# A change to a kernel

A Trainium2 kernel in raw Bass. Each change is traced through the code before it is run; then its result is given, and at the end why.

## The inputs

From the reference program:

~~~python
D_MODEL = 1024
BATCH = 1
SEQ = 2048
DEPTH = 2
DEC_BATCH = 8
DEC_SEQ = 4
PAST_LEN = 4096
PAGE_SIZE = 128
N_MIXERS = 2
N_A = (DEPTH + 1) // 2
N_B = DEPTH // 2
D_PLE = 256
EPS = 1e-6
D_RNN = D_MODEL
N_LRU_BLOCKS = 8
LRU_BLOCK = D_RNN // N_LRU_BLOCKS
CONV_W = 4
LRU_C = 8.0
HEAD_DIM = 64
N_HEADS = D_MODEL // HEAD_DIM
N_KV = N_HEADS // 4
GROUP = N_HEADS // N_KV
Q_W = N_HEADS * HEAD_DIM
KV_W = N_KV * HEAD_DIM
D_ATT = Q_W
WINDOW = 128
BLOCK = 128
ALIBI_MAX = 8.0
NEG_INF = -1e30
kernel_name = 'hybrid_rglru_swa_sink_decoder_step'
_drawn_inputs = setup_inputs
def setup_inputs(seed: int = 0) -> dict:
    key = jax.random.key(seed)
    ks = jax.random.split(key, 26)
    def nrm(k, shape, scale):
        return jax.random.normal(k, shape, jnp.float32) * scale
    a0 = jax.random.uniform(ks[20], (N_A, D_RNN), jnp.float32, 0.9, 0.999)
    s0 = a0 ** (1.0 / LRU_C)
    return {
        'x_prompt': nrm(ks[0], (BATCH, SEQ, D_MODEL), 1.0),
        'x_sample': nrm(ks[1], (DEC_BATCH, DEC_SEQ, D_MODEL), 1.0),
        'p_prompt': nrm(ks[2], (DEPTH, BATCH, SEQ, D_PLE), 1.0),
        'p_sample': nrm(ks[3], (DEPTH, DEC_BATCH, DEC_SEQ, D_PLE), 1.0),
        'state_lru_h': nrm(ks[4], (N_A, DEC_BATCH, D_RNN), 0.5),
        'state_conv': nrm(ks[5], (N_A, DEC_BATCH, CONV_W - 1, D_RNN), 1.0),
        'cache_k': nrm(ks[6], (N_B, DEC_BATCH, WINDOW, N_KV, HEAD_DIM), 1.0),
        'cache_v': nrm(ks[7], (N_B, DEC_BATCH, WINDOW, N_KV, HEAD_DIM), 1.0),
        'norm_g': 1.0 + nrm(ks[8], (DEPTH, D_MODEL), 0.02),
        'final_norm_g': 1.0 + nrm(ks[9], (D_MODEL,), 0.02),
        'ple_norm_g': 1.0 + nrm(ks[10], (DEPTH, D_MODEL), 0.02),
        'w_ple_gate': nrm(ks[11], (DEPTH, D_MODEL, D_MODEL), D_MODEL ** -0.5),
        'w_ple_proj': nrm(ks[12], (DEPTH, D_PLE, D_MODEL), D_PLE ** -0.5),
        'w_in_a': nrm(ks[13], (N_A, D_MODEL, 2 * D_RNN), D_MODEL ** -0.5),
        'conv_w_a': nrm(ks[14], (N_A, CONV_W, D_RNN), CONV_W ** -0.5),
        'conv_b_a': nrm(ks[15], (N_A, D_RNN), 0.01),
        'w_rgate': nrm(ks[16], (N_A, N_LRU_BLOCKS, LRU_BLOCK, LRU_BLOCK), LRU_BLOCK ** -0.5),
        'b_rgate': nrm(ks[17], (N_A, D_RNN), 0.01),
        'w_igate': nrm(ks[18], (N_A, N_LRU_BLOCKS, LRU_BLOCK, LRU_BLOCK), LRU_BLOCK ** -0.5),
        'b_igate': nrm(ks[19], (N_A, D_RNN), 0.01),
        'lru_lambda': jnp.log(s0) - jnp.log1p(-s0),
        'w_out_a': nrm(ks[21], (N_A, D_RNN, D_MODEL), D_RNN ** -0.5),
        'w_in_b': nrm(ks[22], (N_B, D_MODEL, Q_W + 2 * KV_W + D_ATT), D_MODEL ** -0.5),
        'sinks': nrm(ks[23], (N_B, N_HEADS), 0.5),
        'w_out_b': nrm(ks[24], (N_B, D_ATT, D_MODEL), D_ATT ** -0.5),
    }
def setup_inputs(seed=0):
    import zlib
    import numpy as np
    out = dict(_drawn_inputs(seed))
    spreads = {}
    factors = {'final_norm_g': 8.11, 'ple_norm_g': 29.313, 'b_rgate': 8.0, 'b_igate': 8.0, 'sinks': 7.054}
    for name, (base, spread) in spreads.items():
        noise = np.random.default_rng([zlib.crc32(name.encode()), seed]).standard_normal(out[name].shape)
        drawn = base * np.exp(spread * noise) if base else spread * noise
        out[name] = jnp.asarray(drawn.astype(out[name].dtype))
    for name, factor in factors.items():
        out[name] = (out[name] * factor).astype(out[name].dtype)
    return out
~~~

## The kernel

This version passes the check below. Parts that the changes do not touch are left out, as marked.

~~~python
from contextlib import ExitStack
import concourse.bass as bass
from concourse import mybir
F32 = mybir.dt.float32
F32R = mybir.dt.float32r
ALU = mybir.AluOpType
ACT = mybir.ActivationFunctionType
AX_X = mybir.AxisListType.X
D = 1024
KT = D // 128
SEQ = 2048
GROUPS = 4
TP = SEQ // GROUPS
NSEQ, ST = 8, 4
SG = NSEQ // GROUPS
TS = SG * ST
T = TP + TS
C = T // 2
TB = C - TS
TAPS = 4
PREV = TAPS - 1
SEG = PREV + ST
PAD = 2
FLAT = TP + PAD + SG * SEG
XBW = FLAT + PREV
S0 = TP + PAD
NH, HD, NKV = 16, 64, 4
WIN = 128
BLK = 128
NB = TP // BLK
NU = NB * NKV
SW = WIN + ST
EPS = 1e-6
MASKED = 1e33
ORDER = [("X", 0), ("X", 1), ("X", 2)]
# ... lines 36 to 40 left out
Z0 = len(ORDER)
for _m in range(KT):
    ORDER += [("Z", _m), ("P", _m)]
L1 = len(ORDER)
# ... lines 45 to 51 left out
Z1 = len(ORDER)
for _m in range(KT):
    ORDER += [("z", _m), ("p", _m)]
NBLK = len(ORDER)
AT = {b: c for c, b in enumerate(ORDER)}
RING, STAGE = 4, 2
AHEAD = RING - 1
assert NBLK % RING == 0 and NBLK % STAGE == 0
FILL = (KT - 2) * KT // NU
WHOLE = {max(0, -(-KT * (j - 1) // FILL) - 1): j for j in range(1, KT)}
RI_BEFORE = {2: 0, 3: 1}
RI_BEFORE.update({2 * n: n for n in range(2, KT)})
PAIR = []
# ... lines 65 to 71 left out
def before_in_pair(c):
    return next(p for p in range(c - 1, c - NBLK - 1, -1) if PAIR[p % NBLK] == PAIR[c])
FREE_HEAD = 4
def is_small(c):
    return ORDER[c % NBLK][0] in "Pp"
def slope(head):
    return 2.0 ** (-8.0 * (head + 1) / NH)
V_G0, V_G1, V_P0, V_P1, V_FIN = 0, 8, 16, 24, 32
V_CW, V_CB, V_BR, V_BI, V_LAM, V_SINK, V_SINKS = 40, 72, 80, 88, 96, 104, 120
NVEC = 124
N_IN0, N_FIN, N_PL0, N_IN1, N_PL1 = range(5)
NORMS = 5
DVE_CHAIN, ACT_CHAIN = 129, 8
class Stage:
    def __init__(self, nc, ctx, name, per, head=0, step=1):
        self.sem = ctx.enter_context(nc.semaphore(name))
        self.per, self.head, self.step = per, head, step
    def at(self, g, n):
        if isinstance(g, tuple):
            g, n = g[0], n + g[1] * self.per
        assert (isinstance(g, int) and g) or self.head + n > 0
        return g * (self.per * self.step) + (self.head + n) * self.step
def build(nc, A):
    ctx = ExitStack()
    with ctx:
        base = 16512
        place = [base]
        def sb_at(name, shape, dt, offset):
            return nc.alloc_sbuf_tensor_at(name, [128] + list(shape), dt, offset=offset)
        def sb(name, shape, dt=F32):
            n = 4
            for s in shape:
                n *= s
            off = place[0]
            place[0] += (n + 31) // 32 * 32
            return sb_at(name, shape, dt, off)
        H = sb("resid", [KT, T])
        a_at = place[0]
        Ahi = sb("a_hi", [KT, T], F32R)
        Alo = sb("a_lo", [KT, T], F32R)
        Bhi = sb("b_hi", [KT, T], F32R)
        Blo = sb("b_lo", [KT, T], F32R)
        Q = sb_at("q", [KT, T], F32, a_at)
        LR = sb("lru_or_o", [4, FLAT])
# ... lines 116 to 118 left out
        KS = sb_at("ks", [2, SG, SW], F32, p_at)
        KSX = sb_at("ks_swapped", [2, SG, SW], F32, p_at + 4 * 2 * SG * SW)
        VS = sb_at("vs", [SG, NKV * HD], F32, p_at + 8 * 2 * SG * SW)
        VN = sb_at("vs_new", [SG, NKV * HD], F32, p_at + 8 * 2 * SG * SW + 4 * SG * NKV * HD)
        assert 8 * 2 * SG * SW + 8 * SG * NKV * HD <= 16 * T
        WH = sb("w_hi", [RING, KT, 128], F32R)
        WL = sb("w_lo", [RING, KT, 128], F32R)
        WS = sb("w_stage", [STAGE, KT, 128])
        WRI = sb("w_ri", [2 * KT, 128])
        K = sb("k", [2, BLK + TP])
        KX = sb("k_swapped", [2, BLK + TP])
        V = sb("v", [1 + NB, NKV * HD])
        t_at = place[0]
        XB = sb("conv_in", [2, XBW])
        XC = sb("conv_out", [2, FLAT])
        TR = sb("gate_r", [FLAT])
        AA = sb("decay", [FLAT])
        TH = sb("decay_th", [FLAT])
        TI = sb("gate_i", [FLAT])
        SC = sb_at("scores", [3, 4, 2 * BLK], F32, t_at)
        PT = sb_at("probs_t", [2, 4 * BLK], F32, t_at + 12288)
        VT = sb_at("v_t", [2, T], F32, t_at)
        PS_ = sb_at("p_stage", [2, T], F32, t_at)
        XS = sb_at("x_stage", [2, T], F32, t_at + 8 * T)
        assert 16384 <= place[0] - t_at and 16 * T <= place[0] - t_at
        GH = sb("gate_half", [2, T])
        TG = sb("gate_tanh", [3, T])
        R = sb("inv_rms", [T])
        RN = sb("inv_rms_in0", [T])
        SQ = sb("square", [2, T])
        ACC = sb("square_sum", [T])
        ACCN = sb("square_sum_in0", [T])
        DIST = sb("dist", [2 * BLK])
        DIST0 = sb("dist_first", [2 * BLK])
        TBS = sb("bias_s", [2, SG * SW])
        IDN = sb("identity", [128])
        ONE = sb("ones", [128])
        VEC = sb("vec", [NVEC])
        C1 = sb("lru_c", [2, KT])
        EPT = sb("eps", [1])
        QS = sb("qs", [SG, NKV, 32])
        OS = sb("os", [KT, TS])
        HC = sb("h_carry", [KT])
        HST = sb("h_state", [KT, SG])
        HSO = sb("h_state_out", [KT, SG])
        CC = sb("conv_carry", [KT, PREV])
        CST = sb("conv_state", [KT, SG, PREV])
        CSO = sb("conv_state_out", [KT, SG, PREV])
        MX = sb("row_max", [4, 4])
        NM = sb("row_max_neg", [4, 4])
        ES = sb("sink_exp", [4, 4])
        DEN = sb("row_sum", [4, 4])
        SP = sb("softplus_tmp", [6, KT])
        assert place[0] <= nc.sbuf_usable_end, place[0]
        PSUM = ctx.enter_context(nc.psum_tensor("psum", [128, 8, 512], F32))
        def pair(p):
            return PSUM[:, 2 * p:2 * p + 2, 0:C]
        def halves(ap):
            return ap.rearrange("p (a c) -> p a c", a=2)
        def samples(ap):
            return ap.rearrange("p (s t) -> p s t", t=ST)
        def segments(ap):
            return ap.rearrange("p (s w) -> p s w", w=SEG)
        def stage(name, per, head=0, step=1):
            return Stage(nc, ctx, name, per, head, step)
# ... lines 184 to 204 left out
        lo = {o: stage(o + "_lo", KT) for o in ops}
        p_hi, p_lo = stage("p_hi_done", 2), stage("p_lo_done", 2)
        norms = ("in0", "fin", "pl0", "in1", "pl1")
        squared = {o: stage("sq_" + o, KT) for o in norms}
        added = {o: stage("add_" + o, KT - 1, head=int(o == "fin")) for o in norms}
        ms_done = stage("ms_done", NORMS)
        root_done = stage("root_done", NORMS)
        rn_ready = stage("rn_ready", 1)
        h_new = {o: stage("h_" + o, KT) for o in ("in1", "fin")}
        y_fin = stage("y_fin", KT)
        xc_done = stage("xc_done", KT)
        ri_done = stage("ri_done", KT)
        ri_read = stage("ri_read", KT)
        decay_done = stage("decay_done", KT)
# ... lines 219 to 242 left out
        def _(sp):
            def load_weights(g, j):
                if not (isinstance(g, int) and j < STAGE):
                    sp.wait_ge(w_lo.sem, w_lo.at(g, j - STAGE + 1))
                c, s = j % NBLK, j % STAGE
                if is_small(c):
                    n = KT * (ORDER[c][0] == "p") + ORDER[c][1]
                    sp.dma_start(WS[:, s, 0:2, :], A["w_small"][n]).then_inc(w_in[s].sem, 16)
                else:
                    n = sum(not is_small(x) for x in range(c))
                    sp.dma_start(WS[:, s, :, :], A["w_big"][n]).then_inc(w_in[s].sem, 16)
            def group_of(ap, g):
                if isinstance(g, int):
                    return ap[g]
                v = ap[bass.ds(g, 1)]
                if len(ap.shape) == 3:
                    return v.rearrange("a p x -> (a p) x")
                if len(ap.shape) == 4:
                    return v.rearrange("a p x y -> (a p) x y")
                return v.rearrange("a p x y z -> (a p) x y z")
            def load_x(g, k, group):
                if k >= 2 or not isinstance(g, int):
                    sp.wait_ge(lo["in0"].sem, lo["in0"].at(g, k - 1))
                sp.dma_start(XS[:, k % 2, :], group_of(A["x"], group)[:, k, :]).then_inc(x_in[k % 2].sem, 16)
            load_x(0, 0, 0)
            load_x(0, 1, 0)
            for dst, src in ((VEC[:], A["vec"]), (DIST[:], A["dist"][0]), (DIST0[:], A["dist"][1]),
                             (TBS[:], A["bias_s"]), (IDN[:], A["ident"]), (WRI[:], A["w_ri"])):
                sp.dma_start(dst, src).then_inc(consts_in.sem, 16)
            for j in range(STAGE):
                load_weights(0, j)
# ... lines 274 to 278 left out
            with sp.Fori(0, GROUPS) as g:
                for c in range(NBLK):
# ... lines 281 to 295 left out
                    if c == L1 + 3:
                        sp.wait_ge(proj_done.sem, proj_done.at(g, L1))
                        sp.dma_start(KS[:, :, :, 0:WIN], group_of(A["k_cache"], g)).then_inc(ks_in.sem, 16)
                        sp.dma_start(KSX[:, :, :, 0:WIN], group_of(A["k_cache_x"], g)).then_inc(ks_in.sem, 16)
# ... lines 300 to 337 left out
            def split_low(g, j):
                n = 2 if is_small(j) else KT
                pool.wait_ge(w_hi.sem, w_hi.at(g, j + 1))
                nc.gpsimd.tensor_tensor(WL[:, j % RING, 0:n, :], WS[:, j % STAGE, 0:n, :],
                                        WH[:, j % RING, 0:n, :].bitcast(F32), ALU.subtract).then_inc(w_lo.sem, 1)
            def add_square(g, o, k):
                acc = ACCN if o == "in0" else ACC
                slot = {"fin": 0, "in0": 1}.get(o, k % 2)
                pool.wait_ge(squared[o].sem, squared[o].at(g, k + 1))
                if k >= 2:
                    pool.wait_ge(added[o].sem, added[o].at(g, k - 1))
                nc.gpsimd.tensor_tensor(acc[:], acc[:], SQ[:, slot, :], ALU.add).then_inc(added[o].sem, 1)
            def y_value(g, o, i, t):
                pool.wait_ge(silu_done.sem, silu_done.at(g, i + 1))
                tg = TG[:, t % 3]
                if o == "y0":
                    nc.gpsimd.tensor_tensor(tg[:, 0:TP], tg[:, 0:TP], LR[:, t % 4, 0:TP], ALU.mult)
                    ins = nc.gpsimd.tensor_tensor(samples(tg[:, TP:T]), samples(tg[:, TP:T]),
                                                  segments(LR[:, t % 4, S0:])[:, :, PREV:], ALU.mult)
                else:
                    pool.wait_ge(o_read.sem, o_read.at(g, 4 * (t // 2) + NB))
                    nc.gpsimd.tensor_tensor(tg[:, 0:TP], tg[:, 0:TP], LR[:, t % 4, 0:TP], ALU.mult)
                    ins = nc.gpsimd.tensor_tensor(tg[:, TP:T], tg[:, TP:T], OS[:, t, :], ALU.mult)
                ins.then_inc(y_val[o].sem, 1)
            def y_low(g, o, t, dst_lo, dst_hi):
                pool.wait_ge(hi[o].sem, hi[o].at(g, t + 1))
                nc.gpsimd.tensor_tensor(dst_lo[:, t, :], TG[:, t % 3, :], dst_hi[:, t, :].bitcast(F32),
                                        ALU.subtract).then_inc(lo[o].sem, 1)
# ... lines 366 to 412 left out
        def _(act):
            chain = [0]
            def link(g, ins):
                chain[0] += 1
                ins.then_inc(act_chain.sem, 1)
                act.wait_ge(act_chain.sem, act_chain.at(g, chain[0]))
            def split_high(g, j):
                act.wait_ge(w_in[j % STAGE].sem, w_in[j % STAGE].at(g, j // STAGE + 1))
                if not (isinstance(g, int) and j < RING):
                    act.wait_ge(proj_done.sem, proj_done.at(g, j - RING + 1))
                n = 2 if is_small(j) else KT
                nc.scalar.activation(WH[:, j % RING, 0:n, :], WS[:, j % STAGE, 0:n, :], ACT.Copy).then_inc(w_hi.sem, 1)
            def square(g, o, k, src):
                acc = ACCN if o == "in0" else ACC
                slot = {"fin": 0, "in0": 1}.get(o, k % 2)
                back = 1 if o in ("fin", "in0") else 2
                if k > back:
                    act.wait_ge(added[o].sem, added[o].at(g, k - back))
                nc.scalar.activation(acc[:] if k == 0 else SQ[:, slot, :], src, ACT.Square).then_inc(squared[o].sem, 1)
            def scaled_high(g, o, k, dst, src, col):
                nc.scalar.activation(dst, src, ACT.Copy, scale=VEC[:, col:col + 1]).then_inc(hi[o].sem, 1)
            def x_tile(g, k):
                act.wait_ge(x_in[k % 2].sem, x_in[k % 2].at(g, k // 2 + 1))
                square(g, "in0", k, XS[:, k % 2, :])
                scaled_high(g, "in0", k, Ahi[:, k, :], XS[:, k % 2, :], V_G0 + k)
            def root(g, n, banks, dst):
                act.wait_ge(ms_done.sem, ms_done.at(g, n + 1))
                nc.scalar.activation(halves(dst), PSUM[:, banks:banks + 2, 0:C], ACT.Sqrt, scale=1.0 / D,
                                     bias=EPT[:, 0:1]).then_inc(root_done.sem, 1)
            def gate_tanh(g, c, o=None):
                t = ORDER[c][1]
                act.wait_ge(proj_free.sem, proj_free.at(g, c + 1))
                if o and t >= 3:
                    act.wait_ge(lo[o].sem, lo[o].at(g, t - 2))
                nc.scalar.activation(TG[:, t % 3 if o else t % 2, :], GH[:, t % 2, :], ACT.Tanh).then_inc(tanh_done.sem, 1)
            def gates(g, n):
                act.wait_ge(ri_done.sem, ri_done.at(g, n + 1))
                if n:
                    act.wait_ge(lru_done.sem, lru_done.at(g, n))
                hw = FLAT // 2
                two = lambda ap: ap.rearrange("p (a c) -> p a c", a=2)
                nc.scalar.activation(two(TI[:]), PSUM[:, 6:8, 0:hw], ACT.Tanh, scale=0.5,
                                     bias=VEC[:, V_BI + n:V_BI + n + 1])
                nc.scalar.activation(two(TR[:]), PSUM[:, 4:6, 0:hw], ACT.Tanh, scale=0.5,
                                     bias=VEC[:, V_BR + n:V_BR + n + 1]).then_inc(ri_read.sem, 1)
                act.wait_ge(ri_read.sem, ri_read.at(g, n + 1))
                nc.scalar.activation(TH[:], TR[:], ACT.Tanh, scale=C1[:, 1, n:n + 1], bias=C1[:, 1, n:n + 1])
                link(g, nc.scalar.activation(AA[:], TR[:], ACT.Exp, scale=C1[:, 0, n:n + 1], bias=C1[:, 0, n:n + 1]))
                nc.scalar.activation(TR[:], AA[:], ACT.Square).then_inc(decay_done.sem, 1)
            def decay_root(g, n):
                act.wait_ge(q2_done.sem, q2_done.at(g, n + 1))
                nc.scalar.activation(TR[:], TR[:], ACT.Sqrt, scale=0.25).then_inc(q2_root.sem, 1)
            def y_high(g, o, t, dst):
                act.wait_ge(y_val[o].sem, y_val[o].at(g, t + 1))
                nc.scalar.activation(dst[:, t, :], TG[:, t % 3, :], ACT.Copy).then_inc(hi[o].sem, 1)
            def exps(g, ev, sc, width):
                s = ev if ev == 0 else 1 + (ev - 1) % 3
                act.wait_ge(nm_ready.sem, nm_ready.at(g, ev + 1))
                for i in range(4):
                    nc.scalar.activation(sc[:, i, 0:width], sc[:, i, 0:width], ACT.Exp, bias=NM[:, s, i:i + 1],
                                         accum_out=DEN[:, s, i:i + 1])
                nc.scalar.activation(ES[:, s, :], ES[:, s, :], ACT.Exp).then_inc(exp_done.sem, 1)
            act.wait_ge(consts_in.sem, 6 * 16)
            act.wait_ge(dve_setup.sem, 2)
            nc.scalar.activation(SP[:, 1, :], SP[:, 0, :], ACT.Exp, scale=-1.0).then_inc(act_setup.sem, 1)
            act.wait_ge(dve_setup.sem, 3)
            act.wait_ge(memset_done.sem, 8)
            for j in range(STAGE):
                split_high(0, j)
            for k in range(KT):
                x_tile(0, k)
            for j in range(STAGE, AHEAD):
                split_high(0, j)
            root(0, N_IN0, 4, RN[:])
            with act.Fori(0, GROUPS) as g:
                chain[0] = 0
                for c in range(NBLK):
                    kind, m = ORDER[c]
                    if kind == "g":
                        continue
                    split_high(g, c + AHEAD)
                    if c and ORDER[c - 1][0] == "G":
                        y_high(g, "y0", ORDER[c - 1][1], Bhi)
                    if c == 1:
                        root(g, N_FIN, 6, R[:])
                    if c in RI_BEFORE:
                        gates(g, RI_BEFORE[c])
                        decay_root(g, RI_BEFORE[c])
                    if kind == "G":
                        gate_tanh(g, c, "y0")
                    if kind in "Oo":
                        o, V_P, dst = ("pl0", V_P0, Ahi) if kind == "O" else ("pl1", V_P1, Bhi)
                        act.wait_ge(proj_free.sem, proj_free.at(g, c + 1))
                        square(g, o, m, H[:, m, :])
                        scaled_high(g, o, m, dst[:, m, :], H[:, m, :], V_P + m)
                        if m == 6:
                            l = int(kind == "o")
                            act.wait_ge(p_in.sem, p_in.at(g, l + 1))
                            if l:
                                act.wait_ge(kv_out.sem, kv_out.at(g, 3))
                            nc.scalar.activation(Phi[:], PS_[:], ACT.Copy).then_inc(p_hi.sem, 1)
                    if c in (Z0, L1, Z1):
                        root(g, {Z0: N_PL0, L1: N_IN1, Z1: N_PL1}[c], 4, R[:])
                    if kind in "Zz":
                        gate_tanh(g, c)
                        if kind == "z":
                            if m == 0:
                                x_tile((g, 1), 0)
                            if m < KT - 1:
                                x_tile((g, 1), m + 1)
                            else:
                                root((g, 1), N_IN0, 4, RN[:])
                    if kind == "P":
                        act.wait_ge(h_new["in1"].sem, h_new["in1"].at(g, m + 1))
                        square(g, "in1", m, H[:, m, :])
                        scaled_high(g, "in1", m, Bhi[:, m, :], H[:, m, :], V_G1 + m)
                    if kind == "p":
                        act.wait_ge(h_new["fin"].sem, h_new["fin"].at(g, m + 1))
                        square(g, "fin", m, H[:, m, :])
                    if c in (Q1 + 1, Q1 + 2):
                        t = c - Q1 - 1
                        act.wait_ge(v_turned.sem, v_turned.at(g, t + 1))
                        nc.scalar.activation(V[:, 1:, t * 128:(t + 1) * 128],
                                             PSUM[:, 6 + t, :].rearrange("p (b f) -> p b f", f=128), ACT.Copy)
# ... lines 537 to 539 left out
                    if c == G1 - 1:
# ... lines 541 to 544 left out
                        exps(g, 1, SC[:, 0], 2 * BLK)
                        act.wait_ge(t_done.sem, t_done.at(g, 1))
                        nc.scalar.activation(PT[:, 0, :], PSUM[:, 6, :], ACT.Copy)
                        nc.scalar.activation(PT[0:ST, 1, :], PSUM[0:ST, 7, :], ACT.Copy).then_inc(pt_ready.sem, 1)
                        for u in range(NU):
                            kv, b = divmod(u, NB)
                            if u + 1 < NU:
                                exps(g, u + 2, SC[:, (u + 1) % 3], 2 * BLK)
                            act.wait_ge(t_done.sem, t_done.at(g, u + 2))
                            nc.scalar.activation(PT[:], PSUM[:, 6:8, :], ACT.Copy).then_inc(pt_ready.sem, 1)
                            if u in WHOLE:
                                split_high(g, G1 + WHOLE[u] + AHEAD)
                            act.wait_ge(o_done.sem, o_done.at(g, u + 2))
                            s = 2 * (kv % 2)
                            nc.scalar.activation(LR[:, s:s + 2, b * BLK:(b + 1) * BLK],
# ... lines 560 to 563 left out
                                    y_high(g, "y1", t, Ahi)
                            if u in WHOLE:
                                gate_tanh(g, G1 + WHOLE[u], "y1")
                        y_high(g, "y1", KT - 2, Ahi)
                        y_high(g, "y1", KT - 1, Ahi)
                assert chain[0] == ACT_CHAIN, chain[0]
            act.wait_ge(ms_done.sem, ms_done.at(GROUPS, N_FIN + 1))
            nc.scalar.activation(halves(R[:]), PSUM[:, 6:8, 0:C], ACT.Sqrt, scale=1.0 / D,
                                 bias=EPT[:, 0:1]).then_inc(root_done.sem, 1)
        @block.vector
        def _(dve):
            v = nc.vector
            chain = [0]
            def link(g, ins):
                chain[0] += 1
                ins.then_inc(dve_chain.sem, 1)
                dve.wait_ge(dve_chain.sem, dve_chain.at(g, chain[0]))
            def product(g, c):
                dve.wait_ge(proj_done.sem, proj_done.at(g, c + 1))
            def low(g, o, k, dst_lo, dst_hi, src, col):
                dve.wait_ge(hi[o].sem, hi[o].at(g, k + 1))
                v.scalar_tensor_tensor(dst_lo[:, k, :], src, VEC[:, col:col + 1], dst_hi[:, k, :].bitcast(F32),
                                       ALU.mult, ALU.subtract).then_inc(lo[o].sem, 1)
            def inverse(g, n, dst):
                dve.wait_ge(root_done.sem, root_done.at(g, n + 1))
                ins = v.reciprocal(dst, dst)
                if n == N_IN0:
                    ins.then_inc(rn_ready.sem, 1)
                else:
                    link(g, ins)
            def conv(g, n, p):
                xb = XB[:, n % 2, :]
                product(g, AT["X", n])
                seg = segments(xb[:, S0 + PREV:])
                if n == 0:
                    dve.wait_ge(state_in.sem, state_in.at(g, 2))
                    dve.wait_ge(rn_ready.sem, rn_ready.at(g, 1))
                v.tensor_copy(seg[:, :, 0:PREV], CST[:, n])
                v.tensor_copy(xb[:, 0:PREV], CC[:, n])
                v.tensor_tensor(xb[:, PREV:PREV + C], PSUM[:, 2 * p, 0:C], RN[:, 0:C], ALU.mult)
                v.tensor_tensor(xb[:, PREV + C:PREV + TP], PSUM[:, 2 * p + 1, 0:TB], RN[:, C:TP], ALU.mult)
                v.tensor_tensor(seg[:, :, PREV:], samples(PSUM[:, 2 * p + 1, TB:C]), samples(RN[:, TP:T]),
                                ALU.mult).then_inc(proj_free.sem, 1)
                dve.wait_ge(proj_free.sem, proj_free.at(g, AT["X", n] + 1))
                xc = XC[:, n % 2, :]
                link(g, v.tensor_scalar(xc, xb[:, 0:FLAT], VEC[:, V_CW + n:V_CW + n + 1],
                                        VEC[:, V_CB + n:V_CB + n + 1], ALU.mult, ALU.add))
                for k in range(1, TAPS):
                    w = V_CW + KT * k + n
                    ins = v.scalar_tensor_tensor(xc, xb[:, k:k + FLAT], VEC[:, w:w + 1], xc, ALU.mult, ALU.add)
                    if k < PREV:
                        link(g, ins)
                    else:
                        ins.then_inc(xc_done.sem, 1)
                v.tensor_copy(CC[:, n], xb[:, TP:TP + PREV])
                v.tensor_copy(CSO[:, n], seg[:, :, SEG - PREV:])
# ... lines 620 to 633 left out
            def half_gate(g, c, slot, r):
                product(g, c)
                v.scalar_tensor_tensor(halves(GH[:, slot, :]), pair(PAIR[c]), 0.5, halves(r), ALU.mult,
                                       ALU.mult).then_inc(proj_free.sem, 1)
            def silu(g, i):
                dve.wait_ge(tanh_done.sem, tanh_done.at(g, (i if i < KT else i + KT) + 1))
                tg = TG[:, i % KT % 3, :]
                v.scalar_tensor_tensor(tg, tg, 1.0, GH[:, i % 2, :], ALU.add, ALU.mult)\
                 .then_inc(silu_done.sem, 1)
            def embed(g, c, i, m, o):
                s = m % 2
                dve.wait_ge(tanh_done.sem, tanh_done.at(g, i + 1))
                product(g, c + 1)
                v.scalar_tensor_tensor(halves(GH[:, s, :]), halves(TG[:, s, :]), 1.0, pair(3), ALU.add,
                                       ALU.mult).then_inc(proj_free.sem, 1)
                dve.wait_ge(proj_free.sem, proj_free.at(g, c + 2))
                v.scalar_tensor_tensor(H[:, m, :], GH[:, s, :], 0.5, H[:, m, :], ALU.mult, ALU.add)\
                 .then_inc(h_new[o].sem, 1)
            def final(g, k):
                v.scalar_tensor_tensor(H[:, k, :], H[:, k, :], VEC[:, V_FIN + k:V_FIN + k + 1], R[:], ALU.mult,
                                       ALU.mult).then_inc(y_fin.sem, 1)
            def row_max(g, ev, sc, sink):
                s = ev if ev == 0 else 1 + (ev - 1) % 3
                link(g, v.tensor_reduce(MX[:, s, :], sc, AX_X, ALU.max))
                link(g, v.tensor_tensor(MX[:, s, :], MX[:, s, :], VEC[:, sink:sink + 4], ALU.max))
                v.tensor_scalar(NM[:, s, :], MX[:, s, :], -1.0, None, ALU.mult)
                v.tensor_tensor(ES[:, s, :], VEC[:, sink:sink + 4], MX[:, s, :], ALU.subtract).then_inc(nm_ready.sem, 1)
            def scores(g, u):
                kv, b = divmod(u, NB)
                sc = SC[:, u % 3]
                dve.wait_ge(s_done.sem, s_done.at(g, u + 2))
                for i in range(4):
                    ins = v.scalar_tensor_tensor(sc[:, i, :], DIST[:] if b else DIST0[:],
                                                 -slope(4 * kv + 2 * (i % 2) + i // 2),
                                                 PSUM[:, 4 + i // 2, (i % 2) * 2 * BLK:(i % 2 + 1) * 2 * BLK],
                                                 ALU.mult, ALU.add)
                ins.then_inc(s_read.sem, 1)
                dve.wait_ge(s_read.sem, s_read.at(g, u + 2))
                row_max(g, u + 1, sc, V_SINK + 4 * kv)
            def divide(g, ev, sc, width):
                s = ev if ev == 0 else 1 + (ev - 1) % 3
                dve.wait_ge(exp_done.sem, exp_done.at(g, ev + 1))
                link(g, v.tensor_tensor(DEN[:, s, :], DEN[:, s, :], ES[:, s, :], ALU.add))
                link(g, v.reciprocal(DEN[:, s, :], DEN[:, s, :]))
                for i in range(4):
                    ins = v.tensor_scalar(sc[:, i, 0:width], sc[:, i, 0:width], DEN[:, s, i:i + 1], None, ALU.mult)
                ins.then_inc(p_ready.sem, 1)
            n_set = [0]
            def setup(ins):
                n_set[0] += 1
                ins.then_inc(dve_setup.sem, 1)
                dve.wait_ge(dve_setup.sem, n_set[0])
# ... lines 686 to 705 left out
            setup(v.tensor_scalar(C1[:, 0, :], q, -4.0, None, ALU.mult))
            setup(v.tensor_scalar(C1[:, 1, :], q, 4.0, None, ALU.mult))
            for n in range(FREE_HEAD):
                v.memset(SP[:, n, :], 0.0).then_inc(proj_free.sem, 1)
            for k in range(KT):
                low(0, "in0", k, Alo, Ahi, XS[:, k % 2, :], V_G0 + k)
            inverse(0, N_IN0, RN[:])
            with dve.Fori(0, GROUPS) as g:
                chain[0] = 0
                dve.wait_ge(lo["in0"].sem, lo["in0"].at(g, KT))
                link(g, v.memset(XB[:, :, PREV + TP:PREV + S0], 0.0))
                for c in range(NBLK):
                    kind, m = ORDER[c]
# ... lines 719 to 747 left out
                    if kind in "Zz":
# ... lines 749 to 755 left out
                            for k in ((0, 1) if m == 0 else (m + 1,)):
                                if k < KT:
                                    low((g, 1), "in0", k, Alo, Ahi, XS[:, k % 2, :], V_G0 + k)
                        embed(g, c, i, m, "in1" if kind == "Z" else "fin")
                        if m == KT - 1 and kind == "Z":
                            low(g, "in1", m, Blo, Bhi, H[:, m, :], V_G1 + m)
                        if m == KT - 1 and kind == "z":
                            inverse((g, 1), N_IN0, RN[:])
                    if kind == "k":
                        if m == 0:
                            inverse(g, N_IN1, R[:])
                            dve.wait_ge(state_out.sem, state_out.at(g, 2))
                        p = PAIR[c]
                        product(g, c)
# ... lines 770 to 815 left out
                        for t in (K, KX):
                            v.tensor_copy(t[:, :, 0:BLK], t[:, :, TP:TP + BLK])
                        v.tensor_copy(V[:, 0, :], V[:, NB, :])
                        v.tensor_copy(DIST0[:], DIST[:]).then_inc(carry_done.sem, 1)
                assert chain[0] == DVE_CHAIN, chain[0]
            chain[0] = 0
            dve.wait_ge(root_done.sem, root_done.at(GROUPS, N_FIN + 1))
            link(GROUPS, v.reciprocal(R[:], R[:]))
            for k in range(KT):
                final(GROUPS, k)
        @block.tensor
        def _(pe):
            def project(g, c, hi_t, lo_t, ready, k0=0, k1=None):
                nk = 2 if is_small(c) else KT
                k1 = nk if k1 is None else k1
                if k0 == 0:
                    pe.wait_ge(w_lo.sem, w_lo.at(g, c + 1))
                    pe.wait_ge(proj_free.sem, proj_free.at(g, before_in_pair(c) + 1))
                s, p = c % RING, PAIR[c]
                for k in range(k0, k1):
                    if ready is not None:
                        pe.wait_ge(ready.sem, ready.at(g, k + 1))
                    for n, (w, x) in enumerate(((WH, hi_t), (WH, lo_t), (WL, hi_t))):
                        for a in range(2):
                            ins = nc.tensor.matmul(PSUM[:, 2 * p + a, 0:C], w[:, s, k, :], x[:, k, a * C:(a + 1) * C],
                                                   start=(k == 0 and n == 0), stop=(k == nk - 1 and n == 2))
                if k1 == nk:
                    ins.then_inc(proj_done.sem, 1)
            def mean_square(g, o, acc, roots):
                pe.wait_ge(added[o].sem, added[o].at(g, KT - 1))
                if roots is not None:
                    pe.wait_ge(root_done.sem, root_done.at(g, roots))
                for a in range(2):
                    ins = nc.tensor.matmul(PSUM[:, 4 + a, 0:C], ONE[:], acc[:, a * C:(a + 1) * C], start=True, stop=True)
                ins.then_inc(ms_done.sem, 1)
            def final_sum(g):
                pe.wait_ge(added["fin"].sem, added["fin"].at(g, 0))
                pe.wait_ge(proj_free.sem, proj_free.at(g, 0))
                for a in range(2):
                    ins = nc.tensor.matmul(PSUM[:, 6 + a, 0:C], ONE[:], ACC[:, a * C:(a + 1) * C], start=True, stop=True)
                ins.then_inc(ms_done.sem, 1)
            def static_wait():
                pe.wait_ge(memset_done.sem, 8)
            def gate_products(g, n):
                pe.wait_ge(xc_done.sem, xc_done.at(g, n + 1))
                if n == 0:
                    pe.wait_ge(root_done.sem, root_done.at(g, N_FIN + 1))
                else:
                    pe.wait_ge(ri_read.sem, ri_read.at(g, n))
                hw = FLAT // 2
                for w in range(2):
                    for a in range(2):
                        ins = nc.tensor.matmul(PSUM[:, 4 + 2 * w + a, 0:hw], WRI[:, w * KT + n, :],
                                               XC[:, n % 2, a * hw:(a + 1) * hw], start=True, stop=True)
                ins.then_inc(ri_done.sem, 1)
            def turn_values(g, t):
                pe.wait_ge(proj_free.sem, proj_free.at(g, AT["v", t] + 1))
                if t == 0:
                    pe.wait_ge(root_done.sem, root_done.at(g, N_IN1 + 1))
                for b in range(NB):
                    nc.tensor.transpose(PSUM[:, 6 + t, b * 128:(b + 1) * 128], VT[:, t, b * BLK:(b + 1) * BLK], IDN[:])
                for s in range(SG):
                    ins = nc.tensor.matmul(PSUM[0:ST, 4 + t, s * 128:(s + 1) * 128],
                                           VT[:, t, TP + s * ST:TP + (s + 1) * ST], IDN[:], start=True, stop=True)
                ins.then_inc(v_turned.sem, 1)
            def key_half(kv, par):
                return kv % 2 == par
            def unit_scores(g, u):
                kv, b = divmod(u, NB)
                pe.wait_ge(s_read.sem, s_read.at(g, u + 1))
                for j in range(2):
                    for par in range(2):
                        h0 = 64 * par
                        keys = K if key_half(kv, par) else KX
                        ins = nc.tensor.matmul(PSUM[:, 4 + par, j * 2 * BLK:(j + 1) * 2 * BLK],
                                               Q[h0:h0 + 64, 2 * kv + j, b * BLK:(b + 1) * BLK],
                                               keys[h0:h0 + 64, kv // 2, b * BLK:(b + 2) * BLK], start=True, stop=True)
                ins.then_inc(s_done.sem, 1)
            def unit_turn(g, u):
                pe.wait_ge(p_ready.sem, p_ready.at(g, u + 2))
                if u:
                    pe.wait_ge(o_read.sem, o_read.at(g, u))
                else:
                    pe.wait_ge(os_read.sem, os_read.at(g, 1))
                for h in range(2):
                    for i in range(4):
                        ins = nc.tensor.transpose(PSUM[:, 6 + h, i * BLK:(i + 1) * BLK],
                                                  SC[:, u % 3, i, h * BLK:(h + 1) * BLK], IDN[:])
                ins.then_inc(t_done.sem, 1)
            def unit_values(g, u):
                kv, b = divmod(u, NB)
                pe.wait_ge(pt_ready.sem, pt_ready.at(g, u + 2))
                static_wait()
                for par in range(2):
                    for h in range(2):
                        ins = nc.tensor.matmul(PSUM[64 * par:64 * par + 64, 6, 0:2 * BLK],
                                               V[:, b + h, kv * HD:(kv + 1) * HD],
                                               PT[:, h, 2 * par * BLK:2 * (par + 1) * BLK], start=(h == 0), stop=(h == 1))
                ins.then_inc(o_done.sem, 1)
            def sample_scores(g):
                for kv in range(NKV):
                    for s in range(SG):
                        for par in range(2):
                            h0 = 64 * par
                            keys = KS if key_half(kv, par) else KSX
                            ins = nc.tensor.matmul(PSUM[32 * kv:32 * kv + 32, 4 + par, s * SW:(s + 1) * SW],
                                                   QS[h0:h0 + 64, s, kv, :], keys[h0:h0 + 64, kv // 2, s, :],
                                                   start=True, stop=True)
                ins.then_inc(s_done.sem, 1)
            def sample_turn(g):
                pe.wait_ge(p_ready.sem, p_ready.at(g, 1))
                ss = SC[:, 2].rearrange("p a b -> p (a b)")
                for i in range(4):
                    nc.tensor.transpose(PSUM[:, 6, i * 128:(i + 1) * 128], ss[:, i * SW:i * SW + WIN], IDN[:])
                for i in range(4):
                    ins = nc.tensor.matmul(PSUM[0:ST, 7, i * 128:(i + 1) * 128], ss[:, i * SW + WIN:(i + 1) * SW],
                                           IDN[:], start=True, stop=True)
                ins.then_inc(t_done.sem, 1)
# ... lines 934 to 944 left out
                            ins = nc.tensor.matmul(o, VN[0:ST, s, kv * HD:(kv + 1) * HD], PT[0:ST, 1, cols],
                                                   start=False, stop=True)
                ins.then_inc(o_done.sem, 1)
            pe.wait_ge(consts_in.sem, 6 * 16)
            pe.wait_ge(memset_done.sem, 8)
            nc.tensor.matmul(PSUM[:, 0, 0:128], ONE[:], ONE[:], start=True, stop=True).then_inc(proj_done.sem, 1)
            mean_square(0, "in0", ACCN, None)
            with pe.Fori(0, GROUPS) as g:
                for c in range(NBLK):
                    kind, m = ORDER[c]
                    if c in RI_BEFORE:
                        gate_products(g, RI_BEFORE[c])
                    if c == G1 - 1:
                        pe.wait_ge(k_swapped.sem, k_swapped.at(g, 4))
                        pe.wait_ge(ks_in.sem, ks_in.at(g, 3))
                        pe.wait_ge(v_ready.sem, v_ready.at(g, 2))
                    if c == 1:
                        project(g, c, Ahi, Alo, None, 0, KT // 2)
                        final_sum(g)
                        project(g, c, Ahi, Alo, None, KT // 2)
                    elif kind in "XG":
                        project(g, c, Ahi, Alo, lo["in0"] if c == 0 else None)
                    elif kind in "Oo":
                        a, b, o = (Bhi, Blo, "y0") if kind == "O" else (Ahi, Alo, "y1")
                        if m == 0:
                            for k0, k1 in ((0, KT - 2), (KT - 2, KT)):
                                project(g, c, a, b, lo[o], k0, k1)
                                project(g, c + 1, a, b, None, k0, k1)
                        if m > 1:
                            project(g, c, a, b, None)
                    elif kind in "Pp":
                        if m == 0:
                            pe.wait_ge(p_lo.sem, p_lo.at(g, 1 + (kind == "p")))
                        project(g, c, Phi, Plo, None)
                    elif kind in "Zzkvq":
                        a, b, o = (Ahi, Alo, "pl0") if kind == "Z" else (Bhi, Blo, "pl1" if kind == "z" else "in1")
                        if c in (Z0, L1, Z1):
                            project(g, c, a, b, lo[o])
                            n = {Z0: N_PL0, L1: N_IN1, Z1: N_PL1}[c]
                            mean_square(g, o, ACC, n)
                        else:
                            project(g, c, a, b, None)
                        if c == Z1 + 2 * (KT - 1):
                            mean_square((g, 1), "in0", ACCN, 0)
                    if c == Q1:
                        turn_values(g, 0)
                    if c == Q1 + 1:
                        turn_values(g, 1)
                    if c == G1 - 1:
                        project(g, G1, Bhi, Blo, None, 0, KT // 2)
# ... lines 995 to 1015 left out
def kernel(**inputs):
# ... lines 1017 to 1020 left out
    def by_group(prompt, sample, extra=0):
        f = prompt.shape[-1]
        out = np.zeros((GROUPS + extra, T, f), np.float32)
        out[:GROUPS, :TP] = prompt.reshape(GROUPS, TP, f)
        out[:GROUPS, TP:] = sample.reshape(GROUPS, TS, f)
        return np.ascontiguousarray(out.reshape(-1, T, f // 128, 128).transpose(0, 3, 2, 1))
    def w_block(w, m):
        return w[:, m * 128:(m + 1) * 128].reshape(-1, 128, 128).transpose(1, 0, 2)
# ... lines 1029 to 1035 left out
    def cols(v):
        return v.reshape(KT, 128).T
# ... lines 1038 to 1083 left out
    aps = {k: nc.dram_tensor(k, v.shape, F32, kind="ExternalInput").ap() for k, v in arrays.items()}
    aps.update({k: nc.dram_tensor(k, v, F32, kind="ExternalOutput").ap() for k, v in outs.items()})
# ... lines 1086 to 1101 left out
~~~

## The check

Each version is built for the chip and then run in the instruction-level simulator with its race detector on. The run must end, and the outputs must be finite and agree with the reference within bounds. A version can fail by a data race, a semaphore race, a deadlock, NaN or inf, wrong values, a read of memory that it has not written, or a refusal by the build. The simulator fills memory that was never written with NaN and refuses most reads of bytes that still belong to an earlier tile. The race detector takes semaphore waits and drains, with what follows from them, as order. Queue order serves between TensorE's matmuls and transposes, except in the row-tile case below; on another engine it does not order a compute instruction's write after an earlier compute instruction's read, whatever the distance. It also counts as data races, when nothing orders them, two engines on one PSUM bank and 32-partition quadrant, reads included; two matmuls from different row tiles of one tiling mode into one bank and quadrant; and two Pool instructions in which different Q7 cores both read or both write the same 16 partitions, the cores being counted from each operand's start partition. A wait on an engine's compute instruction covers its earlier compute instructions. Most reads of SBUF or PSUM bytes last written under another tensor's name are refused, padding included.

## Change 1, to the kernel above

~~~diff
--- before.py
+++ after.py
@@ -81,7 +81,7 @@
 NVEC = 124
 N_IN0, N_FIN, N_PL0, N_IN1, N_PL1 = range(5)
 NORMS = 5
-DVE_CHAIN, ACT_CHAIN = 129, 8
+DVE_CHAIN, ACT_CHAIN = 130, 8
 class Stage:
     def __init__(self, nc, ctx, name, per, head=0, step=1):
         self.sem = ctx.enter_context(nc.semaphore(name))
@@ -209,7 +209,6 @@
         added = {o: stage("add_" + o, KT - 1, head=int(o == "fin")) for o in norms}
         ms_done = stage("ms_done", NORMS)
         root_done = stage("root_done", NORMS)
-        rn_ready = stage("rn_ready", 1)
         h_new = {o: stage("h_" + o, KT) for o in ("in1", "fin")}
         y_fin = stage("y_fin", KT)
         xc_done = stage("xc_done", KT)
@@ -483,7 +482,6 @@
                 x_tile(0, k)
             for j in range(STAGE, AHEAD):
                 split_high(0, j)
-            root(0, N_IN0, 4, RN[:])
             with act.Fori(0, GROUPS) as g:
                 chain[0] = 0
                 for c in range(NBLK):
@@ -493,6 +491,8 @@
                     split_high(g, c + AHEAD)
                     if c and ORDER[c - 1][0] == "G":
                         y_high(g, "y0", ORDER[c - 1][1], Bhi)
+                    if c == 0:
+                        root(g, N_IN0, 4, RN[:])
                     if c == 1:
                         root(g, N_FIN, 6, R[:])
                     if c in RI_BEFORE:
@@ -514,14 +514,12 @@
                     if c in (Z0, L1, Z1):
                         root(g, {Z0: N_PL0, L1: N_IN1, Z1: N_PL1}[c], 4, R[:])
                     if kind in "Zz":
-                        gate_tanh(g, c)
                         if kind == "z":
                             if m == 0:
                                 x_tile((g, 1), 0)
                             if m < KT - 1:
                                 x_tile((g, 1), m + 1)
-                            else:
-                                root((g, 1), N_IN0, 4, RN[:])
+                        gate_tanh(g, c)
                     if kind == "P":
                         act.wait_ge(h_new["in1"].sem, h_new["in1"].at(g, m + 1))
                         square(g, "in1", m, H[:, m, :])
@@ -567,7 +565,7 @@
                         y_high(g, "y1", KT - 2, Ahi)
                         y_high(g, "y1", KT - 1, Ahi)
                 assert chain[0] == ACT_CHAIN, chain[0]
-            act.wait_ge(ms_done.sem, ms_done.at(GROUPS, N_FIN + 1))
+            act.wait_ge(ms_done.sem, ms_done.at(GROUPS, 1))
             nc.scalar.activation(halves(R[:]), PSUM[:, 6:8, 0:C], ACT.Sqrt, scale=1.0 / D,
                                  bias=EPT[:, 0:1]).then_inc(root_done.sem, 1)
         @block.vector
@@ -586,18 +584,14 @@
                                        ALU.mult, ALU.subtract).then_inc(lo[o].sem, 1)
             def inverse(g, n, dst):
                 dve.wait_ge(root_done.sem, root_done.at(g, n + 1))
-                ins = v.reciprocal(dst, dst)
-                if n == N_IN0:
-                    ins.then_inc(rn_ready.sem, 1)
-                else:
-                    link(g, ins)
+                link(g, v.reciprocal(dst, dst))
             def conv(g, n, p):
                 xb = XB[:, n % 2, :]
                 product(g, AT["X", n])
                 seg = segments(xb[:, S0 + PREV:])
                 if n == 0:
                     dve.wait_ge(state_in.sem, state_in.at(g, 2))
-                    dve.wait_ge(rn_ready.sem, rn_ready.at(g, 1))
+                    inverse(g, N_IN0, RN[:])
                 v.tensor_copy(seg[:, :, 0:PREV], CST[:, n])
                 v.tensor_copy(xb[:, 0:PREV], CC[:, n])
                 v.tensor_tensor(xb[:, PREV:PREV + C], PSUM[:, 2 * p, 0:C], RN[:, 0:C], ALU.mult)
@@ -709,7 +703,6 @@
                 v.memset(SP[:, n, :], 0.0).then_inc(proj_free.sem, 1)
             for k in range(KT):
                 low(0, "in0", k, Alo, Ahi, XS[:, k % 2, :], V_G0 + k)
-            inverse(0, N_IN0, RN[:])
             with dve.Fori(0, GROUPS) as g:
                 chain[0] = 0
                 dve.wait_ge(lo["in0"].sem, lo["in0"].at(g, KT))
@@ -759,8 +752,6 @@
                         embed(g, c, i, m, "in1" if kind == "Z" else "fin")
                         if m == KT - 1 and kind == "Z":
                             low(g, "in1", m, Blo, Bhi, H[:, m, :], V_G1 + m)
-                        if m == KT - 1 and kind == "z":
-                            inverse((g, 1), N_IN0, RN[:])
                     if kind == "k":
                         if m == 0:
                             inverse(g, N_IN1, R[:])
@@ -819,7 +810,7 @@
                         v.tensor_copy(DIST0[:], DIST[:]).then_inc(carry_done.sem, 1)
                 assert chain[0] == DVE_CHAIN, chain[0]
             chain[0] = 0
-            dve.wait_ge(root_done.sem, root_done.at(GROUPS, N_FIN + 1))
+            dve.wait_ge(root_done.sem, root_done.at(GROUPS, 1))
             link(GROUPS, v.reciprocal(R[:], R[:]))
             for k in range(KT):
                 final(GROUPS, k)
@@ -843,7 +834,7 @@
                     ins.then_inc(proj_done.sem, 1)
             def mean_square(g, o, acc, roots):
                 pe.wait_ge(added[o].sem, added[o].at(g, KT - 1))
-                if roots is not None:
+                if roots:
                     pe.wait_ge(root_done.sem, root_done.at(g, roots))
                 for a in range(2):
                     ins = nc.tensor.matmul(PSUM[:, 4 + a, 0:C], ONE[:], acc[:, a * C:(a + 1) * C], start=True, stop=True)
@@ -948,7 +939,6 @@
             pe.wait_ge(consts_in.sem, 6 * 16)
             pe.wait_ge(memset_done.sem, 8)
             nc.tensor.matmul(PSUM[:, 0, 0:128], ONE[:], ONE[:], start=True, stop=True).then_inc(proj_done.sem, 1)
-            mean_square(0, "in0", ACCN, None)
             with pe.Fori(0, GROUPS) as g:
                 for c in range(NBLK):
                     kind, m = ORDER[c]
@@ -958,12 +948,16 @@
                         pe.wait_ge(k_swapped.sem, k_swapped.at(g, 4))
                         pe.wait_ge(ks_in.sem, ks_in.at(g, 3))
                         pe.wait_ge(v_ready.sem, v_ready.at(g, 2))
-                    if c == 1:
-                        project(g, c, Ahi, Alo, None, 0, KT // 2)
-                        final_sum(g)
-                        project(g, c, Ahi, Alo, None, KT // 2)
+                    if c < 2:
+                        ready = None if c else lo["in0"]
+                        project(g, c, Ahi, Alo, ready, 0, KT // 2)
+                        if c:
+                            final_sum(g)
+                        else:
+                            mean_square(g, "in0", ACCN, 0)
+                        project(g, c, Ahi, Alo, ready, KT // 2)
                     elif kind in "XG":
-                        project(g, c, Ahi, Alo, lo["in0"] if c == 0 else None)
+                        project(g, c, Ahi, Alo, None)
                     elif kind in "Oo":
                         a, b, o = (Bhi, Blo, "y0") if kind == "O" else (Ahi, Alo, "y1")
                         if m == 0:
@@ -978,14 +972,17 @@
                         project(g, c, Phi, Plo, None)
                     elif kind in "Zzkvq":
                         a, b, o = (Ahi, Alo, "pl0") if kind == "Z" else (Bhi, Blo, "pl1" if kind == "z" else "in1")
-                        if c in (Z0, L1, Z1):
+                        if c == L1:
+                            project(g, c, a, b, lo[o], 0, KT - 2)
+                            project(g, c + 1, a, b, None, 0, KT - 2)
+                            project(g, c, a, b, lo[o], KT - 2)
+                            mean_square(g, o, ACC, N_IN1)
+                            project(g, c + 1, a, b, None, KT - 2)
+                        elif c in (Z0, Z1):
                             project(g, c, a, b, lo[o])
-                            n = {Z0: N_PL0, L1: N_IN1, Z1: N_PL1}[c]
-                            mean_square(g, o, ACC, n)
-                        else:
+                            mean_square(g, o, ACC, {Z0: N_PL0, Z1: N_PL1}[c])
+                        elif c != L1 + 1:
                             project(g, c, a, b, None)
-                        if c == Z1 + 2 * (KT - 1):
-                            mean_square((g, 1), "in0", ACCN, 0)
                     if c == Q1:
                         turn_values(g, 0)
                     if c == Q1 + 1:
~~~

### Trace

1. The hunks in order.
- `DVE_CHAIN` goes from 129 to 130, and the semaphore `rn_ready` goes.
- ACT: the prologue `root(0, N_IN0, 4, RN[:])` goes. `root(g, N_IN0, 4, RN[:])` appears at c == 0 (banks 4 and 5, RN, `ms_done`, `root_done`). In kind "z", `gate_tanh` moves behind `x_tile`, and the root at m = 7 goes. The tail waits for `ms_done.at(GROUPS, 1)`.
- DVE: `inverse` always links. The in0 inverse moves into `conv` at n == 0. Two old calls go, and the tail waits for `root_done.at(GROUPS, 1)`.
- PE: `if roots is not None` becomes `if roots`. The in0 `mean_square` moves from the prologue and the last z into c == 0, between the halves of the projection.
- PE at L1: blocks L1 and L1+1 are interleaved, with `mean_square` (banks 4 and 5) in between.

2. Counts of `ms_done` and `root_done` (per = 5). Before, the in0 sum for the next group closed each group, so 21 had been counted after the loop and the final sum made 22, which is `at(4, 2)`. Now each trip gives in0, fin, pl0, in1, pl1. Trip 0 reaches 5, trip 1 starts with 6 = `at(1, 1)`, and trip 3 ends at 20. The tail's sum gives 21 = `at(4, 1)`. Roots run in the same order on ACT: c == 0, c == 1, Z0, L1, Z1. Indices 0 to 4 still name the same norms, and both tail waits match.

3. DVE chain. One `inverse(g, N_IN0, ...)` per trip now links, because `conv` with n == 0 runs once a trip, while the old in0 inverse never linked. 129 + 1 = 130. The link waits for the reciprocal before `conv` reads RN in `PSUM[:, 2 * p, 0:C], RN[:, 0:C]`, so the ordering that `rn_ready` gave is kept. The Trainium skill's VectorE page warns that a same-engine read after a write needs a semaphore; `link` is one.

4. Does the new c == 0 order wait in a circle? PE needs `w_lo` for block 0, `proj_free` of the earlier block in the pair, `lo["in0"]` counts 1 to 4, then `added["in0"]` count 7. All are fed from the prologue or from the preceding trip's z blocks. ACT at c == 0 first does `split_high(g, 3)`, needing `proj_done.at(g, 0)`, which stands for blocks already finished, and then waits for `ms_done`. PE sends that from the middle of block 0 without needing anything from this root. DVE waits for `proj_done` of X0 and then the root. No arrow returns to PE's first half, so no cycle forms.

5. `if roots:` drops the wait for the preceding roots, since roots = 0. Can PE overwrite banks 4 and 5 while ACT still reads them for N_PL1? On ACT that root stands at c == Z1, before `x_tile((g, 1), 0)` in the same trip, which increments `hi["in0"]`. DVE's `low` waits for that and increments `lo["in0"]`. PE's first half waits for `lo["in0"].at(g, 1)` before the sum. A wait on an ACT instruction covers earlier ones, so the root's read is ordered. Trip 0 has no earlier root.

6. After the in0 sum, who writes banks 4 and 5 next? `gate_products(g, 0)` at c == 2 waits for `root_done.at(g, 2)`, covering in0 and fin. Could X0 or X1 sit in pair 2? PAIR is left out, but in the passing code ACT's in0 root read banks 4 and 5 with no wait between it and PE's block 0, or block 1 in trip 0; either block in pair 2 would have raced there. So the open accumulation of X0 is in other banks, and a start flag in 4 and 5 does not clear its bits, by the Trainium skill's PSUM page.

7. ACCN now stays alive into block 0. Its next writer is `square` with k == 0 in z block 0 of that trip, after the PL1 root, whose `ms_done` wait covers the in0 matmuls. RN's new write at c == 0 follows the previous trip's RN readers: ACT has since waited for `proj_free` in z blocks, which DVE increments after those reads.

8. Does `x_tile` before `gate_tanh` block? At z with m, `x_tile(m + 1)` needs load m + 1, which needs `lo["in0"]` count m, meaning tile m − 1, issued by DVE at m − 2. It also needs `added["in0"]` count m, for tile m squared at m − 1. For m = 0, k = 0 and 1 need no add. For m = 6, k = 7 needs adds through tile 6. In DVE's printed part the lows stand before `embed`, which waits for tanh; so making `hi` earlier agrees with that order. SP's exact issue point is left out; the printed `load_x` waits do not name tanh.

9. L1. PE runs k 0..5 of L1 with lo waits, k 0..5 of L1+1, k 6..7 of L1, the sum, then k 6..7 of L1+1. The earlier `lo` waits cover L1+1's reads. Weights: slots L1 % 4 and (L1+1) % 4 differ; WH for L1+1 is split by ACT at L1 − 2. The refill of either slot waits for that block's `proj_done`. Increments still come as L1, then L1+1, and `elif c != L1 + 1` prevents a repeat.

10. Could PAIR[L1+1] equal PAIR[L1], making PE wait for a block it has not finished? The lines are left out. Pair 2 for L1+1 is excluded, since the old order would have written it under the root's read without a wait. Pair 3 holds P products; a pair of its own fits alternation, though this is unseen. `mean_square` needs adds and `root_done` count 3, neither depending on L1+1, and DVE's in1 inverse depends only on that sum.

11. The tail: `final_sum` waits for `proj_free.at(g, 0)`, so at GROUPS all DVE readers of R through `half_gate` are done before ACT writes R. The unused extra in0 tiles harm nothing. Its call is in left-out lines.

12. Weighing: counts agree, and no fault is found. The riskiest access is the in0 sum into banks 4 and 5 without its root wait; `pe.wait_ge(ready.sem, ready.at(g, k + 1))` closes it. The remaining doubt is the unseen pair assignment at L1+1 and SP's order. The forecast is a pass.

Verdict before the run: it passes the check (chance of passing: 87 in 100).

### Result

The version passed the check.

## Why change 1 passed

A near version deadlocked:

~~~text
DeadlockException: Deadlock detected!
simulate(): machine quiescent with 15 timeline(s) still parked — deadlock:
  The program has branches, so an instruction said to be still to come may never run.
  Core 0: ACT is stuck at I-2496 (Activation, kernel.py:569): ms_done (Sem145) is 21 and must be >= 22. Everything found on this core that adds to it has run; PE
~~~

From that version to this one:

~~~diff
--- before.py
+++ after.py
@@ -566,5 +566,5 @@
                         y_high(g, "y1", KT - 1, Ahi)
                 assert chain[0] == ACT_CHAIN, chain[0]
-            act.wait_ge(ms_done.sem, ms_done.at(GROUPS, N_FIN + 1))
+            act.wait_ge(ms_done.sem, ms_done.at(GROUPS, 1))
             nc.scalar.activation(halves(R[:]), PSUM[:, 6:8, 0:C], ACT.Sqrt, scale=1.0 / D,
                                  bias=EPT[:, 0:1]).then_inc(root_done.sem, 1)
@@ -811,5 +811,5 @@
                 assert chain[0] == DVE_CHAIN, chain[0]
             chain[0] = 0
-            dve.wait_ge(root_done.sem, root_done.at(GROUPS, N_FIN + 1))
+            dve.wait_ge(root_done.sem, root_done.at(GROUPS, 1))
             link(GROUPS, v.reciprocal(R[:], R[:]))
             for k in range(KT):
~~~

The easiest break is the count at the tail. `ms_done` has five increments per group. Before the change, one in0 sum ran ahead of the loop and each trip ended with the next group's in0 sum: 1 + 4 × 5 = 21 after the loop, and the final sum made 22, which is `at(GROUPS, N_FIN + 1)`.

Now in0 is summed inside its own group, in block 0. Four trips give 20 and the final sum gives 21. `root_done` follows the same count. Both tail waits now say `at(GROUPS, 1)` = 4 × 5 + 1 = 21.

The near version differs only in those two waits. Its message shows ACT parked with "ms_done (Sem145) is 21 and must be >= 22", everything found on the core that adds to it having run. The DVE wait on `root_done` asked for 22 too; the message as printed does not name it.

Inside the loop the indices hold: in0, fin, pl0, in1, pl1 run in that order on PE and ACT. Banks 4 and 5 stay ordered although `if roots:` drops the root wait for in0: the earlier PL1 root precedes `x_tile((g, 1), 0)` on ACT, and that tile leads through `hi` and `lo["in0"]` to PE's wait in `project`. The rule comes from the code: a `wait_ge` must not ask for more than the count that is reached.

On a chip. No chip run of this version is shown, and a pass in the simulator leaves that open.

The trace in hindsight. The forecast was right. Step 2 decided it: 20 after the loop, 21 after the final sum, equal to both tail waits; the near run's 21 against 22 confirms it.

Step 8 has one false detail: the load "needs `lo["in0"]` count m, meaning tile m − 1, issued by DVE at m − 2". For m = 1 that is tile 0, and DVE issues tiles 0 and 1 together at m = 0. The conclusion stands.

Steps 6 and 10 inferred the pairs of X0, X1 and L1 + 1 from the old order, because the `PAIR` lines are left out; step 8 left SP's issue point open, and step 11 the tail's call. The pass settles that none of these deadlocks or races under the checker.

To carry over. When a reduction moves from the end of one loop trip into the next, recount every wait after the loop against the increments that then remain, on each engine that waits there.
